# A change to a kernel

A Trainium2 kernel in raw Bass. Each change is traced through the code before it is run; then its result is given, and at the end why.

## The inputs

From the reference program:

~~~python
D_MODEL = 1024
BATCH = 1
SEQ = 256
DEPTH = 1
D_MIX = D_MODEL
ATTN_HEAD_DIM = 64
ATTN_HEADS = (D_MIX // 2) // ATTN_HEAD_DIM
ATTN_WIDTH = ATTN_HEADS * ATTN_HEAD_DIM
DILATED_PATTERNS = ((128, 1), (512, 4), (2048, 16))
ALIBI_MAX_BIAS = 8.0
HGRN_KEY_DIM = 128
HGRN_VAL_DIM = 128
HGRN_HEADS = (D_MIX - ATTN_WIDTH) // HGRN_VAL_DIM
HGRN_WIDTH = HGRN_HEADS * HGRN_VAL_DIM
HGRN_FDIM = HGRN_HEADS * HGRN_KEY_DIM
HGRN_CHUNK = 64
IN_SPLITS = (ATTN_WIDTH, ATTN_WIDTH, ATTN_WIDTH, HGRN_FDIM, HGRN_FDIM, HGRN_FDIM, HGRN_WIDTH, HGRN_WIDTH)
D_IN = 3 * ATTN_WIDTH + 3 * HGRN_FDIM + 2 * HGRN_WIDTH
N_EXPERTS = 16
CAPACITY_FACTOR = 2
D_FF_EXPERT = D_MODEL
NORM_EPS = 1e-6
NEG_INF = -1e30
HEAD_DIM = 64
D_RWKV = D_MODEL // 2
RWKV_HEADS = D_RWKV // HEAD_DIM
DECAY_LORA = 64
ICL_LORA = 64
GATE_LORA = 128
RWKV_GN_EPS = 64e-5
D_MOBA = D_MODEL // 2
MOBA_HEADS = D_MOBA // HEAD_DIM
MOBA_BLOCK = 256
MOBA_TOPK = 3
MOBA_Q_CHUNK = 32
D_SSM = D_MODEL // 2
def setup_inputs(seed=0):
    out = dict(first_inputs(seed))
    for name, value in second_inputs(seed + 1).items():
        if name != "x":
            out[name + "_2"] = value
    return out
def setup_inputs(seed=0):
    import zlib
    import numpy as np
    out = dict(_drawn_inputs(seed))
    spreads = {}
    factors = {'attn_q_norm_w': 5.498,
     'attn_k_norm_w': 5.786,
     'hgrn_lb_fwd': 4.572,
     'hgrn_lb_bwd': 6.532,
     'hgrn_out_norm_w': 3.288,
     'norm2_w': 2.838,
     'rwkv_w2_2': 5.016,
     'rwkv_a0_2': 8.0,
     'rwkv_k_k_2': 37.032,
     'rwkv_k_a_2': 5.346,
     'rwkv_ln_w_2': 34.56,
     'rwkv_ln_b_2': 64.0,
     'ssm_a_re_2': 200.0,
     'ssm_glu_b_2': 58.331,
     'gate_b_2': 4.498,
     'router_group_b_2': 19.154,
     'router_expert_b_2': 17.732,
     'ln2_b_2': 2.735,
     'ssm_a_im_2': 53.736,
     'ssm_b_re_2': 57.872,
     'ssm_b_im_2': 64.0,
     'ssm_c_re_2': 64.0,
     'ssm_c_im_2': 64.0,
     'ssm_log_dt_2': 46.176}
    for name, (base, spread) in spreads.items():
        noise = np.random.default_rng([zlib.crc32(name.encode()), seed]).standard_normal(out[name].shape)
        drawn = base * np.exp(spread * noise) if base else spread * noise
        out[name] = jnp.asarray(drawn.astype(out[name].dtype))
    for name, factor in factors.items():
        out[name] = (out[name] * factor).astype(out[name].dtype)
    return out
~~~

## The kernel

This version passes the check below. Parts that the changes do not touch are left out, as marked.

~~~python
from contextlib import ExitStack
import numpy as np
import concourse.bass as bass
from concourse import mybir
F32 = mybir.dt.float32
ALU = mybir.AluOpType
ACT = mybir.ActivationFunctionType
AXX = mybir.AxisListType.X
P = 128
SEQ = 256
NT = SEQ // P
DM = 1024
# ... lines 13 to 22 left out
ST = 16
# ... lines 24 to 32 left out
    parts, at = [], {}
# ... lines 34 to 62 left out
                           for m in range(6)], 1))
    put("numbers", np.broadcast_to(np.arange(1, SEQ + 1), (P, SEQ)))
    c = np.arange(4 * HALF_ROOM)
    put("triple_numbers", np.broadcast_to(c % HALF_ROOM + 1 + HALF_ROOM * (c // HALF_ROOM == 0), (P, 4 * HALF_ROOM)))
    w2_at = np.array([W2_AT[e % W2_SLOTS] for e in range(3 * TRIPLES)]).reshape(TRIPLES, 3)
    put("w2_first", np.broadcast_to(w2_at[:, 0], (P, TRIPLES)))
    put("w2_from_first", np.broadcast_to((w2_at - w2_at[:, 0:1]).reshape(-1), (P, 3 * TRIPLES)))
    put("rank_upto", i[:, None] <= i[None, :])
    return np.ascontiguousarray(np.concatenate(parts, 1)), at
COLUMN_VECTORS = [("norm1_w", 8), ("norm2_w", 8), ("norm2_w_by_four", 8), ("q_w", 1), ("k_w", 1), ("lb", 16), ("mu_lora", 2),
                  ("a_re", ST), ("a_im", ST), ("log_dt", ST), ("ssm_d", 4), ("glu_b", 8), ("gate_b", 24)]
LATE_VECTORS = [("ln1_w", 8), ("ln1_b", 8), ("ln1_w_by_eight", 8), ("ln1_b_by_eight", 8)]
ROW_VECTORS = [("out_norm_w", 128), ("router_b", 36), ("mu", 1536), ("w0", HW), ("a0", HW), ("k_k", HW),
               ("k_a", HW), ("r_k", HW), ("gn_w", HW), ("gn_b", HW), ("ln1_w", DM), ("ln1_b", DM),
               ("ln2_w", DM), ("ln2_b", DM)]
SHARED = {
# ... lines 79 to 85 stand in the diff
    "rw_W": ("r_logits", 2), "rw_DW": ("r_aff_turned", 1), "rw_WD": ("r_slots_turned", 1),
    "rw_xv": ("r_gathered", 10), "rw_x1": ("r_gated_turned", 5), "b2_T": ("n1_ms", 1),
    "pu_out0": ("n1_rows", 2), "alone_y": ("n1_T", 4), "ssm_bT": ("alone_y", 1), "alone_y1": ("p1_out0", 6), "ssm_rotated": ("alone_y1", 1),
    "alone_added": ("da_ms", 1), "ssm_scanned": ("alone_added", 4), "ssm_y": ("da_rows", 2), "ssm_gelu_inner": ("p2_out0", 4),
    "ssm_gelu": ("da_T", 4), "pg_out0": ("da_biased", 8), "glu_out": ("da_max", 8),
    "rw_lora": ("da_probs", 8), "rw_pre": ("da_out", 4), "rw_decay": ("hg_lb_less_max", 1),
    "rw_bonus": ("hg_level", 16), "rw_cum_before": ("hg_score", 1),
    "rw_scaled": ("hg_ms", 1), "rw_T": ("hg_rows", 1), "rw_products_out": ("hg_out", 2),
    "rw_inv": ("o1_out0", 4), "rw_xv_out": ("n2_ms", 1), "rw_state": ("n2_rows", 2), "rw_x": ("n2_T", 3),
    "rw_y": ("r_max", 2), "rw_gn_ms": ("r_aff", 1), "rw_y_rows": ("r_slots", 1), "rw_out": ("r_chosen", 2),
    "mb_rows": ("r_gated", 1), "pt_out0": ("r_xin", 10), "pu_out1": ("hg_first_scaled", 1),
    "pr_out0": ("n1_sd", 1), "pm_out0": ("da_sd", 1),
    "glu_sigmoid": ("da_exp", 8), "rw_lora_act": ("da_probsT", 8),
    "rw_gate": ("hg_lb_exp", 1), "rw_post": ("hg_sigmoids", 6), "rw_sd": ("hg_k_pairs", 10),
    "rw_exp": ("hg_score_copied", 4), "rw_W_out": ("hg_o_copied", 1), "rw_u_out": ("hg_gate", 1),
    "rw_y2_out": ("hg_sd", 1), "rw_gn_sd": ("n2_squares", 4), "pn_out0": ("n2_sd", 1),
# ... lines 102 to 116 left out
class Stage:
    def __init__(self, tensor=None, vector=None, scalar=None, gpsimd=None, sync=None, done=None, held=(),
                 mag=None, v=None, y=None, parts=None):
        self.parts = parts
        self.tensor, self.vector, self.scalar, self.gpsimd, self.sync = tensor, vector, scalar, gpsimd, sync
        self.done, self.held, self.mag, self.v, self.y = done, held, mag, v, y
def in_parts(tensor, vector, scalar, **other):
# ... lines 124 to 128 left out
    return Stage(tensor=whole(tensor), vector=whole(vector), scalar=whole(scalar),
# ... lines 130 to 132 left out
    for which in order + "".join(letter * 99 for letter in named):
# ... lines 134 to 166 left out
def along(ap, extra, where):
    dims = [list(x) for x in ap.ap]
    dims.insert(where, [0, extra])
    return bass.AP(tensor=ap.tensor, offset=ap.offset, ap=dims)
def two_blocks(nc, D, const_at, stop=99):
# ... lines 172 to 174 left out
    def inc(name):
        while name in shared:
            name = shared[name][0]
        if name not in sems:
            sems[name] = ctx.enter_context(nc.semaphore(name))
        return sems[name]
    def count(name, n):
        base, first = 0, name
        while name in shared:
            base += shared[name][1]
            name = shared[name][0]
        return inc(first), n + base
    with ctx:
        TOTAL = 52800
        arena = ctx.enter_context(nc.sbuf_tensor("arena", [P, TOTAL], F32))
# ... lines 190 to 216 left out
        def row_source(first, last):
            a, b = row_at[first][0], sum(row_at[last])
            return bass.AP(tensor=D["rows"].tensor, offset=a, ap=[[0, P], [1, b - a]])
# ... lines 220 to 244 left out
        first_units = [column_unit(D["w_in"], 512 * j, 512) for j in (3, 4, 5, 0, 1, 2, 6, 7)]
        first_units += [column_unit(D["w_out"], 512 * j, 512) for j in range(2)]
# ... lines 247 to 249 left out
        GIVEN_UP = 10 + 8 * E1_ROUNDS
        e1_order = [3, 4, 5, 1, 8, 9, 6, 7, 2, 0] + [3, 4, 5, 1, 8, 7, 2, 0] * E1_ROUNDS
        e1_order += [3, 4, 5, 1, 2, 0] * ((UNITS_E1 - GIVEN_UP) // 6)
        U_E1 = len(first_units)
        U_B2 = U_E1 + UNITS_E1
# ... lines 255 to 257 left out
        b2 = [column_unit(D["w_in_2"], OFF_SSM, 512)]
        b2 += [column_unit(D["w_in_2"], 512 * j, 512) for j in range(3)]
        b2 += [column_unit(D["w_in_2"], 1536, 256), *(column_unit(D["w_in_2"], OFF_MOBA + 512 * j, 512) for j in range(2))]
        b2 += [column_unit(D["ssm_glu_w_2"], 0, 1024), column_unit(D["w_in_2"], OFF_MOBA + 1024, 512)]
        b2 += [column_unit(D["w_in_2"], OFF_GATE + 512 * j, 512) for j in range(6)]
        b2 += [column_unit(D[w], 0, 1024) for w in ("w_up_ssm_2", "w_up_rwkv_2", "w_up_moba_2")]
        b2 += [column_unit(D["w_out_2"], 512 * j, 512) for j in range(2)]
# ... lines 265 to 267 left out
        def slot_number(u):
            if u < U_E1:
                return u % A_SLOTS
            if u < U_B2:
                return e1_order[u - U_E1]
# ... lines 273 to 277 left out
        for s, old in enumerate((("u_half_loaded", 16), ("first_loaded", 32), ("router_loaded", 16), ("ssm_bc_loaded", 16),
# ... lines 279 to 285 left out
        def load_unit(sp, u, unit):
            src, k, n = unit
            before = [v for v in range(u) if slot_number(v) == slot_number(u)]
            if before:
                sp.wait_ge(*count("units_used", before[-1] + 1))
            sp.dma_start(slot(u, k, n), src).then_inc(inc(f"slot_loaded{slot_number(u)}"), 16)
        def load_in_halves(sp, u, unit):
            src, k, n = unit
            sp.wait_ge(*count("units_used", max(v for v in range(u) if slot_number(v) == slot_number(u)) + 1))
            sp.dma_start(slot(u, k, n)[:, 0:k // 2], src[:, 0:k // 2]).then_inc(inc(f"slot_loaded{slot_number(u)}"), 16)
            sp.dma_start(slot(u, k, n)[:, k // 2:k], src[:, k // 2:k]).then_inc(inc("u_half_loaded"), 16)
        def load_inputs(sp):
            sp.dma_start(x_sb, D["x"].rearrange("(t p) d -> p t d", p=P)).then_inc(inc("x_loaded"), 16)
            sp.dma_start(const_sb[:, 0:STAYS], D["consts"][:, 0:STAYS]).then_inc(inc("first_loaded"), 16)
            sp.dma_start(vec_sb, D["vectors"][:, 0:n_vec]).then_inc(inc("first_loaded"), 16)
# ... lines 301 to 304 left out
            sp.dma_start(const_sb[:, STAYS:], D["consts"][:, STAYS:n_const]).then_inc(inc("const_loaded"), 16)
            sp.dma_start(rows_a, row_source("out_norm_w", "router_b")).then_inc(inc("const_loaded"), 16)
            sp.dma_start(w_router.rearrange("p (k e) -> p k e", k=KD), D["w_router"].rearrange("k p e -> p k e"))\
# ... lines 308 to 312 left out
        def norm_turned(tag, src, out, raw, weight, scratch, ones, diagonal, spread):
            ss, sd, rs = tiny(2), tiny(2), tiny(2)
            def scalar(act):
                act.wait_ge(*count(tag + "_ones", 1))
                act.activation(sd, ones[:, 0:2], ACT.Sqrt).then_inc(inc(tag + "_root_ready"), 1)
                act.wait_ge(*count(tag + "_root_ready", 1))
                act.wait_ge(*count("x_loaded", 16))
                for t in range(NT):
                    act.activation(scratch, src[:, t], ACT.Square, accum_out=ss[:, t:t + 1])\
                       .then_inc(inc(tag + "_squares"), 1)
                    act.wait_ge(*count(tag + "_squares", t + 1))
                act.wait_ge(*count(tag + "_ms", 1))
                act.activation(sd, rs, ACT.Sqrt).then_inc(inc(tag + "_sd"), 1)
# ... lines 326 to 365 left out
            return Stage(tensor=tensor, vector=vector, scalar=scalar, parts=(spread_roots,))
# ... lines 367 to 375 left out
        def gchain(pool):
            if "g" not in the_chain:
                the_chain["g"] = Chain(pool, "gpsimd_step")
            return the_chain["g"]
        def project(tag, lhs, ready, jobs, lanes=2, v_copy=None, a_copy=None, after=(), places=(0, 1, 2, 3), by_k=None):
# ... lines 381 to 383 left out
            def tensor(pe):
# ... lines 385 to 388 left out
                for j, (u, kind, sub, n, kt, out) in enumerate(jobs):
# ... lines 390 to 396 left out
                    for o, c in blocks:
                        for k in range(kt):
# ... lines 399 to 408 left out
                            if finished:
                                mm.then_inc(inc("units_used"), 1)
# ... lines 411 to 418 left out
                pe.sem_inc(inc("units_used"), 1)
# ... lines 420 to 677 left out
        def hgrn():
# ... lines 679 to 712 left out
            def project_gates(pe):
                for j in range(6):
# ... lines 715 to 720 left out
                    for e in range(2):
                        c = (2 * (j % 2) + e) * P
                        for k in range(KD):
# ... lines 724 to 730 left out
                            if j in (2, 4) and e == 0 and k == 0:
                                mm.then_inc(inc("units_used"), 1)
                    mm.then_inc(inc("hg_projected"), 1)
                pe.wait_ge(*count("hg_projected", 6))
                pe.sem_inc(inc("units_used"), 1)
# ... lines 736 to 772 left out
            def bounds(dve):
# ... lines 774 to 777 left out
                dve.tensor_tensor(e_view[:, :, 0], lbv[:, :, 0], fv, ALU.subtract)
                dve.tensor_tensor(e_view[:, :, 1], lbv[:, :, 1], fv, ALU.subtract).then_inc(inc("hg_lb_less_max"), 1)
# ... lines 780 to 812 left out
            def levels(dve):
# ... lines 814 to 835 left out
                dve.sem_inc(inc("hg_low"), 1)
# ... lines 837 to 927 left out
            return Stage(tensor=project_gates, parts=((level_products, products), (bounds, gates, levels, spots, rows),
# ... lines 929 to 948 left out
        def out_and_route():
# ... lines 950 to 986 left out
            def tensor(pe):
# ... lines 988 to 993 left out
                def route(t, ks):
                    if (t, ks[0]) == (1, 0):
                        pe.wait_ge(*count("n2_T_third", 1))
# ... lines 997 to 1010 left out
                pe.sem_inc(inc("units_used"), 2)
# ... lines 1012 to 1054 left out
            def turn_gated(pe, n):
# ... lines 1056 to 1063 left out
                mm.then_inc(inc("r_gated_turned"), 1)
            def turn_alone(pe):
# ... lines 1066 to 1069 left out
                mm.then_inc(inc("r_gated_turned"), 1)
            def copy_alone(act):
                act.wait_ge(*count("r_gated_turned", 5))
                act.activation(alone_gated_T, bank(7)[:, 0:SEQ], ACT.Copy).then_inc(inc("r_gated_T"), 1)
            def copy_gated(act, n):
                act.wait_ge(*count("r_gated_turned", n + 1))
                act.activation((gated_T, gated_T2)[n // 2][:, 2 * (n % 2):2 * (n % 2) + 2],
                               bank((5, 6, 7, 5)[n]).rearrange("p (g s) -> p g s", g=2), ACT.Copy).then_inc(inc("r_gated_T"), 1)
            def scalar(act):
                def square(n, t, c):
                    act.activation(h2[:, t, c], x_sb[:, t, c], ACT.Square, scale=DM ** -0.5, accum_out=squares[:, n:n + 1])\
                       .then_inc(inc("n2_squares"), 1)
                    act.wait_ge(*count("n2_squares", n + 1))
                def rows(t):
                    act.activation(h2[:, t].rearrange("p (h j q) -> p h q j", h=2, j=4),
                                   x_sb[:, t].rearrange("p (h q j) -> p h q j", h=2, j=4), ACT.Copy,
                                   scale=rs[:, t:t + 1]).then_inc(inc("n2_rows"), 1)
                act.activation(unread, ident[:, 0:1], ACT.Sqrt)
                for n in range(4):
                    act.wait_ge(*count("o1_out0", n + 1))
                    square(n, n // 2, slice(512 * (n % 2), 512 * (n % 2) + 512))
                act.wait_ge(*count("n2_turned", 3))
                act.activation(x2_T[:, 0:4, P:2 * P], turned[2].rearrange("p (k s) -> p k s", k=4), ACT.Copy)\
                   .then_inc(inc("n2_T_third"), 1)
                act.wait_ge(*count("n2_ms", 1))
                act.activation(sd, ms, ACT.Sqrt).then_inc(inc("n2_sd"), 1)
                act.activation(unread, ident[:, 0:1], ACT.Exp)
                act.wait_ge(*count("n2_rs", 1))
                for t in range(NT):
                    act.wait_ge(*count("r_max", t + 1))
                    ins = act.activation(aff[:, t], logits[t], ACT.Exp, scale=rs[:, t:t + 1], bias=nmax[:, t:t + 1],
                                         accum_out=total[:, t:t + 1])
                ins.then_inc(inc("r_exp"), 1)
                rows(0)
                rows(1)
# ... lines 1105 to 1181 left out
            return Stage(tensor=tensor, vector=vector, scalar=scalar, gpsimd=gpsimd,
# ... lines 1183 to 1187 left out
        def experts1():
# ... lines 1189 to 1199 left out
            def sync(sp):
                for e in range(E1):
                    for j, (name, half) in enumerate(weights):
                        u = U_E1 + 6 * e + j
                        if u < U_E1 + 3:
                            sp.wait_ge(*count("hg_score", 1))
                        if U_E1 + 4 <= u < U_E1 + 8:
                            sp.wait_ge(*count("hg_out", 2))
                        if U_E1 + 6 <= u < U_E1 + 8:
                            sp.wait_ge(*count("da_out", HEADS // 2))
                        before = [v for v in range(u) if slot_number(v) == slot_number(u)]
                        if before:
                            sp.wait_ge(*count("units_used", before[-1] + 1))
                        src = D[name][e, 512 * half:512 * half + 512, :].rearrange("(p k) n -> p k n", p=P)
# ... lines 1214 to 1218 left out
            def tensor(pe):
# ... lines 1220 to 1240 left out
                def down_alone(pe):
                    u = U_E1 + 6 * ALONE + 4
                    for half in range(2):
# ... lines 1244 to 1254 left out
                        mm.then_inc(inc("units_used" if half == 0 else "e1_down"), 1)
                    pe.wait_ge(*count("e1_down", E1))
                    pe.sem_inc(inc("units_used"), 1)
                for e in range(E1):
                    u = U_E1 + 6 * e
                    for which, (ps, sem) in enumerate(((gate_ps, "e1_gate"), (up_ps, "e1_up"))):
                        for half in range(2):
# ... lines 1262 to 1265 left out
                            for j in range(4):
                                k = 4 * half + j
                                for c, n in enumerate(QUARTERS):
                                    mm = pe.matmul(ps[32 * c:32 * c + 32], xin[:, e, k], w[:, j, 256 * n:256 * n + 256],
                                                   start=(k == 0), stop=(k == KD - 1))
                                    if k == 0 and c == 0 and (which or e % 4):
                                        mm.then_inc(inc("units_used"), 1)
                                    if k == 3 and c == 3:
                                        mm.then_inc(inc("units_used"), 1)
# ... lines 1275 to 1285 left out
                    for c in range(4):
                        for r in (slice(0, 64), slice(64, 128)):
                            mm = pe.matmul(turned_ps[r, 64 * c:64 * c + 64], by_four[r, c], ident[r, r], start=True, stop=True)
                            if c == 0 and r.start == 0:
                                mm.then_inc(inc("units_used"), 1)
# ... lines 1291 to 1295 left out
                    for half in range(2):
# ... lines 1297 to 1304 left out
                        mm.then_inc(inc("units_used" if half == 0 else "e1_down"), 1)
# ... lines 1306 to 1308 left out
                        turn_alone(pe)
                    if e % 4 == 3:
                        pe.wait_ge(*count("e1_down", e + 1))
                        pe.sem_inc(inc("units_used"), 1)
                    if ends_group(e):
                        combine(e // 4)
            def scalar(act):
                for e in range(E1):
                    act.wait_ge(*count("e1_gate", e + 1))
                    act.activation(hid, gate_ps, ACT.Sigmoid).then_inc(inc("e1_sigmoid"), 1)
                    if e == 3:
                        for n in range(3):
                            copy_gated(act, n)
                    act.wait_ge(*count("e1_turned", e + 1))
                    act.activation(hid_T, turned_ps[:, 0:256], ACT.Copy).then_inc(inc("e1_hid_T"), 1)
                    if e == 3:
# ... lines 1325 to 1332 stand in the diff
            def vector(dve):
                for e in range(E1):
                    dve.wait_ge(*count("e1_sigmoid", e + 1))
                    dve.tensor_tensor(hid, hid, gate_ps, ALU.mult).then_inc(inc("e1_silu"), 1)
                    dve.wait_ge(*count("e1_silu", e + 1))
                    dve.wait_ge(*count("e1_up", e + 1))
                    dve.tensor_tensor(hid, hid, up_ps, ALU.mult).then_inc(inc("e1_hid"), 1)
                    for k in beside.get(e, ()):
                        take_other(dve, k)
                    if e == 2:
                        gate_all(dve)
                    if ends_group(e):
                        dve.wait_ge(*count("e1_down", e + 1))
                        dve.tensor_copy(y_sb[:, 512:1024], y_ps[:, 512:1024]).then_inc(inc("e1_y1"), 1)
                        for j in range(4):
                            dve.wait_ge(*count("e1_combined", 4 * (e // 4) + j + 1))
# ... lines 1349 to 1353 left out
            return Stage(tensor=tensor, vector=vector, scalar=scalar, sync=sync,
# ... lines 1355 to 1357 left out
        def ssm_setup():
            names = ("dt", "x", "y", "p", "em1", "mag", "half", "turns", "s", "c", "sin", "cosm1", "cos", "lre1",
                     "lim", "den", "t0", "t1", "cre", "cim", "en_c", "en_s", "sq_c", "sq_s")
            v = {n: tiny(ST) for n in names}
# ... lines 1362 to 1366 left out
            def scalar(act):
                act.wait_ge(*count("first_loaded", 32))
                act.activation(v["dt"], vec["log_dt"], ACT.Exp).then_inc(inc("ssm_dt"), 1)
                act.wait_ge(*count("ssm_half", 1))
                act.activation(v["s"], v["half"], ACT.Sin)
                act.activation(v["c"], v["t0"], ACT.Sin).then_inc(inc("ssm_sines"), 1)
            def vector(dve):
# ... lines 1374 to 1389 left out
                step(dve.tensor_scalar(v["turns"], v["turns"], magic, None, ALU.subtract))
# ... lines 1391 to 1396 left out
                dve.tensor_scalar(v["t0"], v["t1"], -1.0, float(np.pi / 2), ALU.mult, ALU.add).then_inc(inc("ssm_half"), 1)
# ... lines 1398 to 1402 left out
                step(dve.tensor_tensor(v["lre1"], v["lre1"], v["cosm1"], ALU.add))
                step(dve.tensor_tensor(v["lim"], v["mag"], v["sin"], ALU.mult))
                step(dve.tensor_tensor(v["den"], a_re, a_re, ALU.mult))
                step(dve.tensor_tensor(v["t1"], a_im, a_im, ALU.mult))
                step(dve.tensor_tensor(v["den"], v["den"], v["t1"], ALU.add))
                step(dve.reciprocal(v["den"], v["den"]))
                step(dve.tensor_tensor(v["cre"], v["lre1"], a_re, ALU.mult))
                step(dve.tensor_tensor(v["t1"], v["lim"], a_im, ALU.mult))
                step(dve.tensor_tensor(v["cre"], v["cre"], v["t1"], ALU.add))
                step(dve.tensor_tensor(v["cre"], v["cre"], v["den"], ALU.mult))
                step(dve.tensor_tensor(v["cim"], v["lim"], a_re, ALU.mult))
                step(dve.tensor_tensor(v["t1"], v["lre1"], a_im, ALU.mult))
                step(dve.tensor_tensor(v["cim"], v["cim"], v["t1"], ALU.subtract))
                dve.tensor_tensor(v["cim"], v["cim"], v["den"], ALU.mult).then_inc(inc("ssm_params"), 1)
            return Stage(vector=vector, scalar=scalar, mag=v["mag"], v=v)
        ssm_par = ssm_setup()
# ... lines 1419 to 1447 stand in the diff
                step(pool.tensor_copy(v["en_s"], v["sin"]))
                for m in range(8):
                    n = 1 << m
                    for a in range(0, n, 64):
                        w = min(n, 64)
                        ec, es = along(v["en_c"], w, 2), along(v["en_s"], w, 2)
                        c0, s0 = cos3[:, :, a:a + w], sin3[:, :, a:a + w]
                        c1, s1 = cos3[:, :, n + a:n + a + w], sin3[:, :, n + a:n + a + w]
                        tmp = ssm_tmp[:, 0:ST * w].rearrange("p (s c) -> p s c", s=ST)
                        mul(c1, c0, ec)
                        mul(tmp, s0, es)
                        step(pool.tensor_tensor(c1, c1, tmp, ALU.subtract))
                        mul(s1, s0, ec)
                        mul(tmp, c0, es)
                        step(pool.tensor_tensor(s1, s1, tmp, ALU.add))
                    mul(v["sq_c"], v["en_c"], v["en_c"])
                    mul(v["sq_s"], v["en_s"], v["en_s"])
                    mul(v["en_s"], v["en_s"], v["en_c"])
# ... lines 1466 to 1472 stand in the diff
        ssm_cos = cols.take("ssm_cos", ST * SEQ, top=True).rearrange("p (s c) -> p s c", s=ST)
        ssm_sin = cols.take("ssm_sin", ST * SEQ, top=True).rearrange("p (s c) -> p s c", s=ST)
        ssm_tmp = cols.take("ssm_tmp", 1024, top=True)
        ssm_tab = ssm_tables()
        cols.release(*moe1.held, "ssm_tmp")
        def load_block2(sp, load_early_experts):
            for n, unit in enumerate(b2):
                if n == B2_SLOTS:
                    sp.wait_ge(*count("r_gated_T", 5))
                    sp.dma_start(const_sb[:, STAYS:], D["consts"][:, STAYS:n_const]).then_inc(inc("const_again"), 16)
                    sp.wait_ge(*count("e1_down", E1))
                    sp.dma_start(w_router2, D["w_router_2"].rearrange("(k p) e -> p k e", p=P)).then_inc(inc("late_loaded"), 16)
                    sp.dma_start(late_sb, D["vectors"][:, n_vec:]).then_inc(inc("late_loaded"), 16)
                if U_B2 + n == U_GATE + 5:
                    sp.wait_ge(*count("rw_inv", 6))
                if U_B2 + n == U_OUT2:
                    sp.wait_ge(*count("rw_out", 2))
# ... lines 1490 to 1495 stand in the diff
        def turn_x1():
            def tensor(pe):
                pe.wait_ge(*count("r_gated_T", 5))
                keep_busy(pe, bank(2), 256)
                for half, sem in enumerate(("alone_y", "alone_y1")):
                    pe.wait_ge(*count(sem, 1))
                    for q in range(4):
                        r = slice(32 * q, 32 * q + 32)
                        mm = pe.matmul(turned_x(2 * q + half), alone_y[r, half * P:(half + 1) * P], alone_gated_T[r],
                                       start=False, stop=(half == 1))
                        if half:
                            mm.then_inc(inc("b2_turned"), 1)
                keep_busy(pe, bank(2), 512)
            def products_by_tokens(pe):
                for k in (2, 6):
# ... lines 1511 to 1530 left out
            def scalar(act):
                for j in (1, 3):
                    act.wait_ge(*count("b2_turned", j + 1))
                    act.activation(x1T[:, 2 * j:2 * j + 2], bank(3 + j).rearrange("p (k s) -> p k s", k=2), ACT.Copy)\
                       .then_inc(inc("b2_T1"), 1)
            def copied(k):
                return (("b2_T", "b2_T1")[k // 2 % 2], k // 4 + 1)
            return Stage(tensor=tensor, vector=vector, scalar=scalar, done=copied, parts=(products_by_tokens,))
        turn3 = turn_x1()
        uT = cols.take("uT", 4 * SEQ, top=True).rearrange("p (c s) -> p c s", c=4)
        proj_u = project("pu", x1T, ("b2_T", 1),
                         [(U_SSM, "T", s, 512, KD, uT[:, 2 * s:2 * s + 2]) for s in range(2)], places=(0, 1), by_k=turn3.done)
        half_ring = arena[:, 0:(SLOTS - B2_SLOTS) * UNIT]
        rkv = half_ring[:, 0:3072].rearrange("p (t c) -> p t c", t=NT)
        lora_z = cols.take("lora_z", 2 * (SEQ + 1)).rearrange("p (e s) -> p e s", e=2)
        jobs = [(U_RWKV + c, "tok", t, 512, KD, rkv[:, t, 512 * c:512 * (c + 1)]) for c in range(3) for t in range(NT)]
        jobs += [(U_LORA, "T", 0, 256, KD, lora_z[:, :, 1:SEQ + 1])]
        proj_rkv = project("pr", x1T, ("b2_T", 2), jobs, places=(6, 7), **by_scalar)
        def ssm():
            bT = cols.take("bT", 1024, top=True).rearrange("p (r q s) -> p r q s", r=2, q=4)
            xs = [cols.take(f"ssm_x{j}", 1024, top=True).rearrange("p (r s) -> p r s", r=2) for j in range(2)]
            ts = cols.take("ssm_t", 1024, top=True).rearrange("p (r s) -> p r s", r=2)
            prs = [a.rearrange("p (r s) -> p r s", r=4) for a in (cols.take("ssm_p", 2048, top=True), half_ring[:, 10240:12288])]
            yT = bb.rearrange("p (c s) -> p c s", c=4)
            c_re, nc_re, nc_im = bc_sb[:, 1024:1536], bc_sb[:, 0:512], bc_sb[:, 512:1024]
            flat_cos, flat_sin = (a.rearrange("p s c -> p (s c)") for a in (ssm_cos, ssm_sin))
# ... lines 1557 to 1563 stand in the diff
                    for q in range(4):
                        mm = pe.transpose(bank(r)[:, q * P:(q + 1) * P], src[:, q * P:(q + 1) * P], ident)
                    mm.then_inc(inc("ssm_b_turned"), 1)
                yield
                pe.wait_ge(*count("ssm_bT", 1))
                def drive_two(q):
                    if q:
                        pe.wait_ge(*count("ssm_rotated", 2 * q))
                    for r in range(2):
                        for i in range(4):
                            rows = slice(32 * i, 32 * i + 32)
                            mm = pe.matmul(bank(i)[:, r * SEQ:(r + 1) * SEQ], bT[rows, r, q], uT[rows, q], start=True, stop=True)
                            if r and i % 2:
                                mm.then_inc(inc("ssm_driven"), 1)
                def emit(q):
                    pe.wait_ge(*count("ssm_products", 2 * q + 2))
                    if q >= 2:
                        pe.wait_ge(*count("ssm_y", q - 1))
                    for n, c in enumerate((c_re, nc_re, nc_im, nc_im)):
# ... lines 1583 to 1597 left out
            def vector(dve):
                step = vchain(dve)
                dve.wait_ge(*count("ssm_tables", 1))
                dve.memset(lora_z[:, :, 0:1], 0.0)
                dve.memset(rw_before[0:1, 0], 0.0).then_inc(inc("rw_first_row"), 1)
                dve.wait_ge(*count("ssm_b_turned", 2))
# ... lines 1604 to 1608 left out
                for s in range(HB):
# ... lines 1610 to 1613 left out
                    ts_ = ts.rearrange("p r (i s) -> p r i s", i=2)
# ... lines 1615 to 1623 left out
                    step(dve.tensor_tensor(x[:, 1], x[:, 1], ts_[:, 1], ALU.subtract))
# ... lines 1625 to 1627 left out
                            part = x[:, r, i]
                            last = dve.tensor_tensor_scan(part, mag[:, tile:tile + 1].broadcast_to([P, SEQ]), part,
                                                          0.0, ALU.mult, ALU.add)
                    last.then_inc(inc("ssm_scanned"), 1)
                    if s % 2 and s >= 3:
                        finish(s // 2 - 1)
                finish(3)
                y = yT.rearrange("p c s -> p (c s)")
                inner = ts.rearrange("p r s -> p (r s)")
                dve.wait_ge(*count("ssm_y", 4))
                step(dve.tensor_tensor(inner, y, y, ALU.mult))
                step(dve.tensor_scalar(inner, inner, 0.044715, 1.0, ALU.mult, ALU.add))
                dve.tensor_tensor(inner, inner, y, ALU.mult).then_inc(inc("ssm_gelu_inner"), 1)
                dve.wait_ge(*count("ssm_gelu_sigmoid", 1))
                dve.tensor_tensor(y, y, inner, ALU.mult).then_inc(inc("ssm_gelu"), 1)
            def scalar(act):
                inner = ts.rearrange("p r s -> p (r s)")
                act.wait_ge(*count("ssm_gelu_inner", 1))
                act.activation(inner, inner, ACT.Sigmoid, scale=float(2 * np.sqrt(2 / np.pi))).then_inc(inc("ssm_gelu_sigmoid"), 1)
            def gpsimd(pool):
                for s in range(HB):
                    c, sn = flat_cos[:, 512 * s:512 * s + 512], flat_sin[:, 512 * s:512 * s + 512]
                    x, pr = xs[s % 2], prs[s % 2]
                    pool.wait_ge(*count("ssm_scanned", s + 1))
                    if s >= 2:
                        pool.wait_ge(*count("ssm_emitted", s // 2))
                    pool.tensor_tensor(pr[:, 0], x[:, 0], c, ALU.mult)
                    pool.tensor_tensor(pr[:, 1], x[:, 1], sn, ALU.mult)
                    pool.tensor_tensor(pr[:, 2], x[:, 0], sn, ALU.mult)
                    pool.tensor_tensor(pr[:, 3], x[:, 1], c, ALU.mult).then_inc(inc("ssm_products"), 1)
            cols.release("bc", "ssm_cos", "ssm_sin", "ssm_x0", "ssm_x1", "ssm_t", "ssm_p", "bT", "uT")
            return Stage(vector=vector, scalar=scalar, gpsimd=gpsimd, y=yT, parts=(tensor, None, None))
        rw_before = half_ring[:, 7168:10240].rearrange("p (t c) -> p t c", t=NT)
        ssm_scan = ssm()
        zg = cols.take("zg", 2048, top=True).rearrange("p (c s) -> p c s", c=8)
        glu_proj = project("pg", ssm_scan.y, ("ssm_gelu", 1),
                           [(U_GLU, "T", s, 1024, 4, zg[:, 2 * s:2 * s + 2]) for s in range(4)])
        ycT = cols.take("ycT", 1024).rearrange("p (c s) -> p c s", c=4)
        def glu_gate():
            def scalar(act):
                for sem, n in glu_proj.done:
                    act.wait_ge(*count(sem, n))
                for c in range(4):
                    ins = act.activation(zg[:, 4 + c], zg[:, 4 + c], ACT.Sigmoid, bias=vec["glu_b"][:, 4 + c:5 + c])
                ins.then_inc(inc("glu_sigmoid"), 1)
# ... lines 1673 to 1680 left out
            return Stage(vector=vector, scalar=scalar)
# ... lines 1682 to 1699 left out
        def rwkv():
# ... lines 1701 to 1727 left out
            D_, DT, Ws, Cs = (take(n, 1024).rearrange("p (n s) -> p n s", n=16) for n in ("D", "DT", "W", "C"))
# ... lines 1729 to 1749 left out
            def scalar(act):
                act.wait_ge(*count("ssm_gelu_inner", 1))
                act.dma_start(first_rows, row_source("mu", "a0")).then_inc(inc("rw_rows_loaded"), 16)
                act.dma_start(wa, D["lora_wa"]).then_inc(inc("rw_lora_loaded"), 16)
                act.dma_start(wg, D["lora_g"]).then_inc(inc("rw_lora_loaded"), 16)
# ... lines 1755 to 1941 left out
            def shift(dve):
                step = vchain(dve)
                TT, mul, add, sub = dve.tensor_tensor, ALU.mult, ALU.add, ALU.subtract
# ... lines 1945 to 1964 left out
            def vector(dve):
                step = vchain(dve)
                TT, mul, add, sub = dve.tensor_tensor, ALU.mult, ALU.add, ALU.subtract
# ... lines 1968 to 2090 left out
            return Stage(vector=vector, parts=(tensor, shift, scalar, move_rows))
# ... lines 2092 to 2099 left out
        def merge():
            branches = ((2, ycT, ("glu_out", 1)), (0, yaT, ("rw_out", 2)), (1, ybT, ("mb_out", 3)))
            jobs = [(place, b, y, ready, j) for place, (b, y, ready) in enumerate(branches) for j in range(KD // 2)]
            def tensor(pe):
                pe.wait_ge(*count("rw_y", NCH))
                for i, (place, b, y, ready, j) in enumerate(jobs):
# ... lines 2106 to 2111 left out
                    for e in range(2):
                        d = 2 * j + e
                        for k in range(4):
# ... lines 2115 to 2118 left out
                            if place and j == 0 and e == 0 and k == 0:
                                mm.then_inc(inc("units_used"), 1)
# ... lines 2121 to 2126 left out
                pe.sem_inc(inc("units_used"), 1)
# ... lines 2128 to 2144 left out
            return Stage(parts=(tensor, vector, None))
# ... lines 2146 to 2171 left out
        def load_ln_rows(act):
            act.wait_ge(*count("mg_T", KD // 2))
            act.dma_start(numbers, D["consts"][:, n_const:]).then_inc(inc("ln_rows_loaded"), 16)
# ... lines 2175 to 2181 left out
        def out_and_norm():
# ... lines 2183 to 2190 left out
            def tensor(pe):
                def project_out(t, c, ks):
# ... lines 2193 to 2195 left out
                    for k in ks:
                        mm = pe.matmul(bank(2 * t + c), mergedT[:, k, t * P:(t + 1) * P], slot(u, KD, 512)[:, k],
                                       start=(k == 0), stop=(k == KD - 1))
                        if (t, c, k) == (1, 1, 0):
                            mm.then_inc(inc("units_used"), 1)
# ... lines 2201 to 2237 left out
                pe.sem_inc(inc("units_used"), 1)
# ... lines 2239 to 2242 left out
            def scalar(act):
                act.activation(unread, ident[:, 0:1], ACT.Sqrt)
                for t in range(NT):
                    for half in range(2):
                        if (t, half) == (1, 1):
                            load_first_ln_rows(act)
                        if (t, half) == (1, 1):
                            for j, src in ((0, turned[3]), (2, bank(6))):
                                act.wait_ge(*count("x2_turned", 4 + j // 2))
                                act.activation(x3T[:, 4 + j:6 + j, P:2 * P],
                                               src[:, j * P:(j + 2) * P].rearrange("p (k s) -> p k s", k=2), ACT.Copy)\
                                   .then_inc(inc("x2_T"), 1)
                            continue
                        act.wait_ge(*count("x2_turned", 2 * t + half + 1))
                        act.activation(x3T[:, 4 * half:4 * half + 4, t * P:(t + 1) * P],
                                       turned[2 * t + half].rearrange("p (k s) -> p k s", k=4), ACT.Copy).then_inc(inc("x2_T"), 1)
                    act.wait_ge(*count("l1_var", t + 1))
                    act.activation(sd[:, t:t + 1], ms[:, t:t + 1], ACT.Sqrt).then_inc(inc("l1_sd"), 1)
# ... lines 2261 to 2310 left out
            return Stage(tensor=tensor, vector=vector, scalar=scalar, v=normal_rows)
# ... lines 2312 to 2329 left out
        def route2():
# ... lines 2331 to 2366 left out
            def scalar(act):
                out_norm2.v(act)
                act.wait_ge(*count("r2_gmax", 1))
                for t in range(NT):
                    ins = act.activation(eg[:, t], lg[:, t, 0:NG], ACT.Exp, bias=gmax[:, t:t + 1], accum_out=gsum[:, t:t + 1])
                ins.then_inc(inc("r2_group"), 1)
                act.wait_ge(*count("r2_emax", 1))
                for t in range(NT):
                    ins = act.activation(weight2[:, t], em[:, t], ACT.Exp, bias=emax[:, t:t + 1])
                ins.then_inc(inc("r2_exp"), 1)
                for k in range(KD):
                    if k % 2 == 0:
                        act.wait_ge(*count("r2_gathered", k // 2 + 1))
                    take_tokens(act, tokens2[0], k, bank(k // 2)[:, (k % 2) * P:(k % 2 + 1) * P]).then_inc(inc("r2_tokens"), 1)
            def vector(dve):
# ... lines 2382 to 2393 left out
                step(dve.tensor_scalar(g, g, 1.0, -OTHER, ALU.subtract, ALU.mult))
# ... lines 2395 to 2451 left out
            return Stage(tensor=tensor, vector=vector, scalar=scalar, parts=(None, rows, None))
        routing2 = route2()
        class Finish:
# ... lines 2455 to 2465 left out
            def scalar(self, act):
                act.activation(self.unread, ident[:, 0:1], ACT.Sqrt)
                for t in range(NT):
                    act.wait_ge(*count("l2_var", t + 1))
                    act.activation(self.sd[:, t:t + 1], self.ms[:, t:t + 1], ACT.Sqrt).then_inc(inc("l2_sd"), 1)
            def rows(self, dve):
                step = vchain(dve)
                dve.wait_ge(*count("ln2_rows_loaded", 32))
                for t in range(NT):
                    dve.wait_ge(*count("l2_sd", t + 1))
                    step(dve.reciprocal(self.rs[:, t:t + 1], self.sd[:, t:t + 1]))
                    for n in range(2):
                        c = slice(512 * n, 512 * n + 512)
                        dve.scalar_tensor_tensor(x_sb[:, t, c], bank(2 * t + n), self.mean_var[t][:, 0:1], ln_rows["ln2_w"][:, c],
                                                 ALU.subtract, ALU.mult).then_inc(inc("l2_scaled"), 1)
# ... lines 2481 to 2484 left out
        def experts2():
# ... lines 2486 to 2507 left out
            def load_in(sp, s, e, parts=(0, 1)):
                words = slice(2048 * parts[0], 2048 * parts[-1] + 2048)
                src = D["expert_w_in_2"][bass.ds(e, 1)].rearrange("o p n -> (o p) n")
# ... lines 2511 to 2514 left out
            def load_down(sp, s, e):
                src = D["expert_w_down_2"][bass.ds(e, 1)].rearrange("o d n -> (o d) n")
                sp.dma_start(w2[s][:, 4096:6144], src.rearrange("(p k) n -> p (k n)", p=P)).then_inc(inc(f"m2_down_loaded{s}"), 16)
            def load_lone(sp):
                sp.wait_ge(*count("o2_product", 4))
                src = D["expert_w_down_2"][bass.ds(LONE, 1)].rearrange("o d n -> (o d) n")
# ... lines 2521 to 2543 left out
            def sync(sp):
# ... lines 2545 to 2591 left out
                sp.wait_ge(*count("units_used", U_OUT2 + 1))
                load_in(sp, 2, 2)
                sp.wait_ge(*count("units_used", U_END))
# ... lines 2595 to 2735 left out
            def scalar(act):
                def tokens_from(tokens, gathered):
                    for k in range(KD):
                        if k % 4 == 0:
                            act.wait_ge(*count("m2_gathered", gathered + k // 4 + 1))
                        ins = take_tokens(act, tokens, k, y_ps[:, k * P:(k + 1) * P])
                        if k % 4 == 3:
                            ins.then_inc(inc("m2_tokens"), 1)
                def few(act):
                    def sigmoid(u):
                        act.wait_ge(*count("m2_in", u + 1))
                        act.activation(hid[u % 2], in_ps[:, 0:FF2], ACT.Sigmoid).then_inc(inc("m2_sigmoid"), 1)
                    def take_turned(u):
                        act.wait_ge(*count("m2_turned", u + 1))
                        act.activation(turned[u % 2], turned_ps, ACT.Copy).then_inc(inc("m2_turned_out"), 1)
                    def take_out(u):
                        act.wait_ge(*count("m2_down", u + 1))
                        act.activation(y_sb[:, 512:1024], y_ps[:, 512:1024], ACT.Copy).then_inc(inc("m2_y1"), 1)
                    for u in range(LAST - 1):
                        sigmoid(u)
                        take_turned(u)
                        tokens_from(tokens_of(u + 1), 2 * nth(u + 1) - 2)
                        if u == SPARE:
                            tokens_from(tokens_of(LAST), 2 * nth(LAST) - 2)
                        if u < LAST - 2:
                            take_out(u)
                    for u in (LAST - 1, LAST):
                        sigmoid(u)
                        take_out(u - 1)
                        take_turned(u)
                    take_out(LAST)
                def many(act):
                    def unit(act, g, u, last):
                        done = g * R + (u + 1)
                        tokens_from(tokens2[0], g * (2 * R) + 2 * u)
                        act.wait_ge(*count("m2_in", done))
                        act.activation(hid[0], in_ps[:, 0:FF2], ACT.Sigmoid).then_inc(inc("m2_sigmoid"), 1)
                        act.wait_ge(*count("m2_turned", done))
                        act.activation(turned[0], turned_ps, ACT.Copy).then_inc(inc("m2_turned_out"), 1)
                        act.wait_ge(*count("m2_down", done))
                        act.activation(y_sb[:, 512:1024], y_ps[:, 512:1024], ACT.Copy).then_inc(inc("m2_y1"), 1)
                    pair_units(act, unit)
                either(act, few, many)
                finish.scalar(act)
# ... lines 2780 to 2835 left out
            return Stage(tensor=tensor, vector=vector, scalar=scalar, sync=sync, parts=(load_early,))
        moe2 = experts2()
        def store(sp):
            for t in range(NT):
                for n in range(2):
                    c = slice(512 * n, 512 * n + 512)
                    sp.wait_ge(*count("l2_out", 2 * t + n + 1))
                    sp.dma_start(D["out"][t * P:(t + 1) * P, c], x_sb[:, t, c]).then_inc(inc("out_stored"), 16)
# ... lines 2844 to 2874 left out
        def _(dve):
            norm1.vector(dve)
            ssm_par.vector(dve)
# ... lines 2878 to 2888 left out
            dve.wait_ge(*count("ssm_tables", 1))
# ... lines 2890 to 2900 left out
        def _(act):
            norm1.scalar(act)
            ssm_par.scalar(act)
# ... lines 2904 to 2913 left out
            act.wait_ge(*count("ssm_tables", 1))
# ... lines 2915 to 2936 left out
        def _(pool):
            attention1.gpsimd(pool)
            routing.gpsimd(pool)
            ssm_tab.gpsimd(pool)
            ssm_scan.gpsimd(pool)
        return cols
def kernel(**inputs):
    import concourse.bacc as bacc
    from concourse.bass_utils import run_bass_kernel_spmd
    def a(name):
        return np.asarray(inputs[name])
    def column(v, n):
        return np.reshape(v, (n, P)).T
    def twice(v):
        return np.reshape(v, (ST, P)).T
# ... lines 2952 to 2971 left out
    def block_diagonal(v):
        out = np.zeros((2, HD, ST, 2, 16), np.float32)
        for parity in range(2):
            out[parity, :, :, parity, :] = np.transpose(v[parity::2], (1, 0, 2))
        return out.reshape(P, ST * 32)
    b_re, b_im = a("ssm_b_re_2")[0], a("ssm_b_im_2")[0]
    c_re, c_im = (np.transpose(a(n)[0], (0, 2, 1)) for n in ("ssm_c_re_2", "ssm_c_im_2"))
    arrays = {
# ... lines 2980 to 2982 left out
        "ssm_bc": np.concatenate([block_diagonal(v) for v in (b_re, b_im, c_re, c_im)], 1),
# ... lines 2984 to 2994 left out
    D = {n: nc.dram_tensor("in_" + n, v.shape, F32, kind="ExternalInput").ap() for n, v in arrays.items()}
    D["out"] = nc.dram_tensor("out", (SEQ, DM), F32, kind="ExternalOutput").ap()
    two_blocks(nc, D, const_at)
    r = run_bass_kernel_spmd(nc, [{"in_" + n: v for n, v in arrays.items()}], core_ids=[0])
    return r.results[0]["out"].reshape(1, SEQ, DM)
~~~

## The check

Each version is built for the chip and then run in the instruction-level simulator with its race detector on. The run must end, and the outputs must be finite and agree with the reference within bounds. A version can fail by a data race, a semaphore race, a deadlock, NaN or inf, wrong values, a read of memory that it has not written, or a refusal by the build. The simulator fills memory that was never written with NaN and refuses most reads of bytes that still belong to an earlier tile.

## Change 1, to the kernel above

~~~diff
--- before.py
+++ after.py
@@ -79,7 +79,7 @@
     "l1_rows1": ("l1_sd", 2), "hg_projected": ("unit0_half_loaded", 16), "n1_raw": ("x_loaded", 16), "u_half_loaded": ("n1_raw", 4), "hg_first_scaled": ("n1_squares", 2),
     "rw_D_turned": ("n1_spread", 1), "e1_y1": ("n1_ones", 1), "rw_DT_odd": ("e1_y1", 4), "e1_y": ("n1_root_ready", 1),
     "b2_turned": ("n1_turned", 4), "r_round": ("p1_product", 6), "pu_product": ("r_round", 5),
-    "n2_T_third": ("p2_product", 4), "ssm_b_turned": ("n2_T_third", 1),
+    "n2_T_third": ("p2_product", 4), "ssm_b_turned": ("n2_T_third", 1), "ssm_inputs": ("ssm_half", 1),
     "alone_products": ("da_turned", 4), "ssm_driven": ("alone_products", 4), "pr_product": ("da_scores", 8), "ssm_emitted": ("da_probs_turned", 8),
     "pm_product": ("da_weighed", 4), "pg_product": ("hg_level_used", 16), "rw_lora_out": ("hg_o", 2),
     "rw_cum": ("hg_turned", 2), "rw_turned": ("o1_product", 4), "rw_products": ("n2_turned", 4),
@@ -1325,8 +1325,6 @@
                         copy_gated(act, 3)
                     if e == 4:
                         copy_alone(act)
-                    if e == GIVEN_UP // 6:
-                        ssm_tab.scalar(act)
                     if ends_group(e):
                         act.wait_ge(*count("e1_down", e + 1))
                         act.activation(y_sb[:, 0:512], y_ps[:, 0:512], ACT.Copy).then_inc(inc("e1_y"), 1)
@@ -1419,29 +1417,16 @@
         def ssm_tables():
             v = ssm_par.v
             cos3, sin3 = ssm_cos, ssm_sin
-            def scalar(act):
-                act.wait_ge(*count("units_used", U_E1 + GIVEN_UP))
-                act.wait_ge(*count("r_gated_turned", 4))
-                act.dma_start(bc_sb, D["ssm_bc"]).then_inc(inc("ssm_bc_loaded"), 16)
+            def load_bc(sp):
+                sp.wait_ge(*count("units_used", U_E1 + GIVEN_UP))
+                sp.wait_ge(*count("r_gated_turned", 4))
+                sp.dma_start(bc_sb, D["ssm_bc"]).then_inc(inc("ssm_bc_loaded"), 16)
             def gpsimd(pool):
                 step = gchain(pool)
                 pool.wait_ge(*count("ssm_params", 1))
                 pool.wait_ge(*count("units_used", U_E1 + GIVEN_UP))
                 pool.wait_ge(*count("r_gated_turned", 4))
-                pool.wait_ge(*count("ssm_bc_loaded", 16))
                 mul = lambda o, a, b: step(pool.tensor_tensor(o, a, b, ALU.mult))
-                b_re, b_im, c_re, c_im = (bc_sb[:, 512 * j:512 * j + 512] for j in range(4))
-                r3 = lambda a: a.rearrange("p (s c) -> p s c", s=ST)
-                t3 = ssm_tmp[:, 0:512]
-                cre, cim = (along(v[n], 32, 2) for n in ("cre", "cim"))
-                mul(r3(bb_re), r3(b_re), cre)
-                mul(r3(t3), r3(b_im), cim)
-                step(pool.tensor_tensor(bb_re, bb_re, t3, ALU.subtract))
-                mul(r3(bb_im), r3(b_im), cre)
-                mul(r3(t3), r3(b_re), cim)
-                step(pool.tensor_tensor(bb_im, bb_im, t3, ALU.add))
-                step(pool.tensor_scalar(b_re, c_re, -1.0, None, ALU.mult))
-                step(pool.tensor_scalar(b_im, c_im, -1.0, None, ALU.mult))
                 step(pool.memset(cos3[:, :, 0:1], 1.0))
                 step(pool.memset(sin3[:, :, 0:1], 0.0))
                 step(pool.tensor_copy(v["en_c"], v["cos"]))
@@ -1466,7 +1451,21 @@
                     step(pool.tensor_tensor(v["en_c"], v["sq_c"], v["sq_s"], ALU.subtract))
                     step(pool.tensor_tensor(v["en_s"], v["en_s"], v["en_s"], ALU.add))
                 pool.sem_inc(inc("ssm_tables"), 1)
-            return Stage(gpsimd=gpsimd, scalar=scalar)
+                pool.wait_ge(*count("ssm_bc_loaded", 16))
+                b_re, b_im, c_re, c_im = (bc_sb[:, 512 * j:512 * j + 512] for j in range(4))
+                r3 = lambda a: a.rearrange("p (s c) -> p s c", s=ST)
+                t3 = ssm_tmp[:, 0:512]
+                cre, cim = (along(v[n], 32, 2) for n in ("cre", "cim"))
+                mul(r3(bb_re), r3(b_re), cre)
+                mul(r3(t3), r3(b_im), cim)
+                step(pool.tensor_tensor(bb_re, bb_re, t3, ALU.subtract))
+                mul(r3(bb_im), r3(b_im), cre)
+                mul(r3(t3), r3(b_re), cim)
+                step(pool.tensor_tensor(bb_im, bb_im, t3, ALU.add))
+                step(pool.tensor_scalar(b_re, c_re, -1.0, None, ALU.mult))
+                step(pool.tensor_scalar(b_im, c_im, -1.0, None, ALU.mult))
+                pool.sem_inc(inc("ssm_inputs"), 1)
+            return Stage(gpsimd=gpsimd, parts=(load_bc,))
         bc_sb = cols.take("bc", 2048, top=True)
         bb = cols.take("bb", 1024, top=True)
         bb_re, bb_im = bb[:, 0:512], bb[:, 512:1024]
@@ -1490,6 +1489,7 @@
                     load_early_experts(sp)
                 if n == 0:
                     load_in_halves(sp, U_B2, unit)
+                    ssm_tab.parts[0](sp)
                     continue
                 load_unit(sp, U_B2 + n, unit)
         x1T = cols.take("x1T", KD * SEQ).rearrange("p (k s) -> p k s", k=KD)
@@ -1557,7 +1557,7 @@
             mag = ssm_par.mag
             HB = ST // 2
             def tensor(pe):
-                pe.wait_ge(*count("ssm_tables", 1))
+                pe.wait_ge(*count("ssm_inputs", 1))
                 pe.wait_ge(*count("pu_out0", 1))
                 pe.wait_ge(*count("pu_out1", 1))
                 for r, src in enumerate((bb_re, bb_im)):
~~~

### Trace

1. The hunks, in order.
- Hunk 1 adds `"ssm_inputs": ("ssm_half", 1)` to `SHARED`: the new name counts on the `ssm_half` semaphore with base 1.
- Hunk 2 removes `ssm_tab.scalar(act)` from ACT's loop in `experts1`.
- Hunk 3 turns that function into `load_bc(sp)`, a DMA into `bc_sb` (2048 words). It also removes the `ssm_bc_loaded` wait and eight Pool operations from before the table loop.
- Hunk 4 puts the wait and operations after `pool.sem_inc(inc("ssm_tables"), 1)`, followed by an increment of `ssm_inputs`. These operations touch `bc_sb`, `bb` and `ssm_tmp[:, 0:512]`.
- Hunk 5 calls `ssm_tab.parts[0](sp)` after the first block-2 unit.
- Hunk 6 changes PE's wait in `ssm` from `ssm_tables` to `ssm_inputs`.

2. Does `ssm_inputs` confuse the old `ssm_half` wait? DVE increments `ssm_half` to 1, and ACT waits for 1 before the two `Sin` activations. `count("ssm_inputs", 1)` returns the value 2. Pool first waits for `ssm_params`. DVE gives that at the end of `ssm_setup`, where its inputs include the sines that ACT computed after its wait. Pool's increment therefore comes after ACT's wait, and PE's wait for 2 needs both increments. The printed names close this; other users of the same root in left-out `SHARED` lines cannot be checked.

3. Are the `bc_sb` bytes present when Pool reads them? The DMA increments by 16, and `pool.wait_ge(*count("ssm_bc_loaded", 16))` stands before the first read of `b_re`. The Trainium skill's DMA page says the full 16 means the data landed, provided no second in-flight DMA shares the semaphore. The list near line 278 contains `("ssm_bc_loaded", 16)`, so some later slot semaphore appears to continue that count. Which slot it is, and when it is loaded, depends on lines left out. This remains a secondary concern.

4. Can the moved DMA deadlock? SP issues `load_in_halves(sp, U_B2, unit)`, then waits for `units_used` at `U_E1 + GIVEN_UP` and for `r_gated_turned` at 4. The latter arrives from PE in `experts1`. Neither increment needs `ssm_bc_loaded`. PE next needs `ssm_inputs` in `ssm`, after `pu_out0` and `pu_out1`. Pool needs only `ssm_params`, the two early counts and the load. No cycle appears in the printed lines.

5. Could the destination of the moved load still be in use? SP repeats both waits that ACT had, and Pool uses the same two before it writes the neighbouring `ssm_cos` and `ssm_sin`. The routing results that PE turns precede the fourth `r_gated_turned`. The exact former owner of `bc` is not printed, but nothing printed shows an uncovered access.

6. Pool's table loop, by hand. At m=0, n=1 and w=1, so `tmp` is `ssm_tmp[:, 0:16]`. At m=3, n=8 and w=8, so it is 128 words. At m=6, w=64 and it fills 1024 words. At m=7, n=128 and the inner loop runs at a=0 and a=64, again with 1024 words. All operations are chained with `step`, and then `ssm_tables` rises. The table values do not depend on `bb`, so moving the preparation leaves cos and sin unchanged. `c_re` and `c_im` are still read before the ring of negations overwrites `b_re` and `b_im`, which `bb` has already consumed. The arithmetic closes.

7. PE's reads: the transposes read `bb_re` and `bb_im`, and `emit` reads `nc_re`, `nc_im` and `c_re`. All follow `pe.wait_ge(*count("ssm_inputs", 1))` on PE. DVE's rotations read cos and sin after its own `ssm_tables` wait, and Pool's reads come later, behind the waits of its own `step` chain. These close.

8. What else did `ssm_tables` protect? `t3 = ssm_tmp[:, 0:512]` is now written and read after that signal: `mul(r3(t3), r3(b_im), cim)`, the subtract, `mul(r3(t3), r3(b_re), cim)` and the add. Yet `cols.release(*moe1.held, "ssm_tmp")` still gives the 1024 words away straight after the tables stage. Who takes them, and behind which wait?

9. The later takes are `x1T` (2048 words, low end), `uT` (4 * 256 = 1024 words, `top=True`), `lora_z`, then `bT`, `ssm_x0`, `ssm_x1`, `ssm_t` and `ssm_p` from the top. `ssm_tmp` was itself the last top allocation, with exactly 1024 words. `uT` is the first top allocation after its release and has the same size. The allocator is left out, and `moe1.held` frees other ranges in the same call, so the address cannot be proved.

10. Would every candidate be safe anyway? `bT` is written by DVE after `ssm_b_turned` reaches 2, which PE raises only after `ssm_inputs`. The `ssm_x` tiles are filled after `ssm_driven`, later still. Those close. `uT` does not: it is written by the `pu` copies, whose completion `pu_out0` and `pu_out1` PE awaits separately from `ssm_inputs`. `x1T` is written by `turn_x1`, earlier still. Neither has a printed dependence on `ssm_inputs`.

11. The main bodies show `dve.wait_ge(*count("ssm_tables", 1))` and `act.wait_ge(*count("ssm_tables", 1))`. ACT reads no table in any printed stage, so its wait is best explained as guarding memory that the tables stage used and that ACT then overwrites: the released `ssm_tmp`. After the change that signal arrives before Pool's last four uses of `t3`. The remaining `gpsimd_step` increments are waited on only by Pool's chain in what is printed.

12. A schedule for the failure: Pool raises `ssm_tables` and waits for the bc load or begins `mul(r3(bb_re), ...)`. DVE and ACT pass their waits and write `uT`. Pool then writes `t3` to the same words. No semaphore orders the two. If the overwrite lands later it would also spoil `uT`, but the unordered access comes first. Even when Pool finishes sooner, the pair has no ordering edge.

13. The slot semaphore of step 3 returns briefly. A block-2 slot load that was formerly ordered through `ssm_tables` after Pool's bc wait may no longer be so, since the signal now precedes that wait. The slot mapping is left out, so this ranks below the memory fault.

14. Ranking: the strongest fault is the use of `ssm_tmp` after the signal that frees it, against the copies into `uT`, or `x1T`. It depends on placement, but size, allocation order and ACT's otherwise unexplained wait point to it. The shared `ssm_bc_loaded` count is second. The forecast is a data race; a pass would require `uT` and `x1T` to lie away from `ssm_tmp`.

Verdict before the run: it fails with a data race (chance of passing: 27 in 100).

### Result

The version failed with a data race.

~~~text
RaceCondition: Single-core race (core 0)
WRITE(arena) without proper synchronization with prior op READ(arena) which is Pool instruction #112, but this WRITE is only synchronized with Pool instructions through #109.
Prior Instruction I-10577 :  PL TensorTensor wait:S[gpsimd_step]>=100 out=[dt.float32@arena_set+49728:[[52800, 128], [1, 512]]] in=[dt.float32@arena_set+49728:[[52800, 128], [1, 512]], dt.float32@arena_set+40512:[[52800, 128], [1, 512]]] op=AluOpType.subtract  update:S[gpsimd_step]++1
Current Instruction I-8317 : DVE TensorCopy wait:S[p1_product]>=12 out=[dt.float32@arena_set+40512:[[52800, 128], [1, 512]]] in=[dt.float32@psum_set:[[4096, 128], [1, 512]]]  update:S[n1_rows]++1
~~~

## Trying a fix

Steps 8 to 12 found it: Pool #112, the subtract, reads `t3` at 40512; the DVE copy there is `pu_out0` (root `n1_rows`) into `uT`, ordered only through #109. The preparation must leave released memory. Step 13's likely lost `ssm_bc_loaded` ordering needs an SP wait.

~~~diff
--- before.py
+++ after.py
@@ -1455,12 +1455,11 @@
                 b_re, b_im, c_re, c_im = (bc_sb[:, 512 * j:512 * j + 512] for j in range(4))
                 r3 = lambda a: a.rearrange("p (s c) -> p s c", s=ST)
-                t3 = ssm_tmp[:, 0:512]
                 cre, cim = (along(v[n], 32, 2) for n in ("cre", "cim"))
                 mul(r3(bb_re), r3(b_re), cre)
-                mul(r3(t3), r3(b_im), cim)
-                step(pool.tensor_tensor(bb_re, bb_re, t3, ALU.subtract))
                 mul(r3(bb_im), r3(b_im), cre)
-                mul(r3(t3), r3(b_re), cim)
-                step(pool.tensor_tensor(bb_im, bb_im, t3, ALU.add))
+                mul(r3(b_im), r3(b_im), cim)
+                step(pool.tensor_tensor(bb_re, bb_re, b_im, ALU.subtract))
+                mul(r3(b_re), r3(b_re), cim)
+                step(pool.tensor_tensor(bb_im, bb_im, b_re, ALU.add))
                 step(pool.tensor_scalar(b_re, c_re, -1.0, None, ALU.mult))
                 step(pool.tensor_scalar(b_im, c_im, -1.0, None, ALU.mult))
@@ -1478,4 +1477,5 @@
             for n, unit in enumerate(b2):
                 if n == B2_SLOTS:
+                    sp.wait_ge(*count("ssm_bc_loaded", 16))
                     sp.wait_ge(*count("r_gated_T", 5))
                     sp.dma_start(const_sb[:, STAYS:], D["consts"][:, STAYS:n_const]).then_inc(inc("const_again"), 16)
~~~

The products now go in place into `b_re` and `b_im`, each after its last other use, and the negations overwrite both afterwards. After `ssm_tables` Pool touches only `bc_sb`, `bb` and the small parameters, so `uT` is free. The arithmetic and step count stay the same. SP's added wait needs only its own earlier DMA, so no cycle arises. The risk left is a semaphore race from a slot load before `B2_SLOTS`, or another hidden user of the early signal. Chance of passing: 77 in 100.

The patched version passed the check.

The run confirms that working in place in `b_re` and `b_im` cures the fault: `ssm_tmp` is not used after its signal. The patched version was not run on a chip. SP's added wait rests on left-out slot lines, no run tested it alone, and it may be order beyond need.

The forecast's "Pool touches only `bc_sb`, `bb` and the small parameters" is false: `ssm_scan.gpsimd` later uses `x`, `c`, `sn` and `pr`.

## Why change 1 failed

Before the change Pool's last use of `t3` stood before `pool.sem_inc(inc("ssm_tables"), 1)`, so the `ssm_tables` waits also covered the handing on of `ssm_tmp`. The rule is from the code: a signal covers a released buffer only if its last use precedes the signal.

On a chip it is a real hazard: the Trainium skill's architecture page says unsynchronized engine accesses to one memory are one. A late Pool write would spoil `uT`, and an early DVE copy would spoil `bb_re`; not run.

The trace in hindsight. Steps 8 to 12 decided it. Step 9 left the address open; the message settles it: `uT` starts where `t3` was.

Step 4 is false: "after `pu_out0` and `pu_out1`". PE waits for `ssm_inputs` first, then those two; its deadlock finding survives.

Step 5 rested on an unseen former owner. Step 10 rested on left-out lines for the `ssm_x` fills. Step 13 guessed at the slot mapping; the patched version adds a wait for that guess, and the runs do not show whether it was needed. Step 11 inferred the purpose of ACT's wait, which no run shows.

To carry over. When work is moved behind a completion signal, list every buffer it uses, scratch included, and check whether the signal was also what let the next owner of a released range write there.
